# A change to a kernel

A Trainium2 kernel in Tile for eight cores. Each change is traced through the code before it is run; then its result is given, and at the end why.

## The inputs

From the reference program:

~~~python
D_MODEL = 1024
BATCH = 1
SEQ = 1024
DEPTH = 1
CHUNK = 64
CONV_DIM = 512
CONV_WIDTH = 31
SB_HEADS = 8
SB_HEAD_DIM = 64
SB_DIM = SB_HEADS * SB_HEAD_DIM
Q_BLOCK = 128
N_BRANCH = 2
PEER_HEADS = 8
PEER_KEY_DIM = 256
PEER_HALF = PEER_KEY_DIM // 2
N_KEYS = 128
N_EXPERTS = N_KEYS * N_KEYS
PEER_TOPK = 16
TOKEN_BLOCK = 128
LN_EPS = 1e-5
DEEPNORM_ALPHA = (2.0 * DEPTH) ** 0.25
DEEPNORM_BETA = (8.0 * DEPTH) ** -0.25
COL_CONV = 0
COL_Q = COL_CONV + 2 * CONV_DIM
COL_K = COL_Q + SB_DIM
COL_V = COL_K + SB_DIM
COL_GATE = COL_V + SB_DIM
IN_COLS = COL_GATE + N_BRANCH * D_MODEL
kernel_name = "hybrid_conv_stickbreak_peer_deepnorm"
_drawn_inputs = setup_float32
def setup_float32(seed: int = 0) -> dict:
    key = jax.random.key(0)
    ks = jax.random.split(key, 24)
    L, D = DEPTH, D_MODEL
    f32 = jnp.float32
    nrm = lambda k, shape, s: jax.random.normal(k, shape, f32) * s
    x = jax.random.normal(ks[0], (BATCH, SEQ, D), f32)
    w_in = nrm(ks[1], (L, D, IN_COLS), D ** -0.5)
    col_scale = jnp.ones((IN_COLS,), f32).at[COL_V:COL_GATE].set(DEEPNORM_BETA)
    w_in = w_in * col_scale
    b_in = nrm(ks[2], (L, IN_COLS), 0.02)
    conv_w_dw = nrm(ks[3], (L, CONV_WIDTH, CONV_DIM), CONV_WIDTH ** -0.5)
    conv_b_dw = nrm(ks[4], (L, CONV_DIM), 0.02)
    conv_ln_g = 1.0 + nrm(ks[5], (L, CONV_DIM), 0.02)
    conv_ln_b = nrm(ks[6], (L, CONV_DIM), 0.02)
    conv_w_pw2 = nrm(ks[7], (L, CONV_DIM, D), DEEPNORM_BETA * CONV_DIM ** -0.5)
    conv_b_pw2 = nrm(ks[8], (L, D), 0.02)
    sb_w_o = nrm(ks[9], (L, SB_DIM, D), DEEPNORM_BETA * SB_DIM ** -0.5)
    w_out = nrm(ks[10], (L, D, D), DEEPNORM_BETA * D ** -0.5)
    b_out = nrm(ks[11], (L, D), 0.02)
    ln1_g = 1.0 + nrm(ks[12], (L, D), 0.02)
    ln1_b = nrm(ks[13], (L, D), 0.02)
    peer_w_q = nrm(ks[14], (L, D, PEER_HEADS * PEER_KEY_DIM), D ** -0.5)
    peer_keys_1 = nrm(ks[15], (L, PEER_HEADS, N_KEYS, PEER_HALF), PEER_HALF ** -0.5)
    peer_keys_2 = nrm(ks[16], (L, PEER_HEADS, N_KEYS, PEER_HALF), PEER_HALF ** -0.5)
    peer_u = nrm(ks[17], (L, N_EXPERTS, D), D ** -0.5)
    peer_v = nrm(ks[18], (L, N_EXPERTS, D), DEEPNORM_BETA)
    ln2_g = 1.0 + nrm(ks[19], (L, D), 0.02)
    ln2_b = nrm(ks[20], (L, D), 0.02)
    return {"x": x, "w_in": w_in, "b_in": b_in,
            "conv_w_dw": conv_w_dw, "conv_b_dw": conv_b_dw,
            "conv_ln_g": conv_ln_g, "conv_ln_b": conv_ln_b,
            "conv_w_pw2": conv_w_pw2, "conv_b_pw2": conv_b_pw2,
            "sb_w_o": sb_w_o, "w_out": w_out, "b_out": b_out,
            "ln1_g": ln1_g, "ln1_b": ln1_b,
            "peer_w_q": peer_w_q, "peer_keys_1": peer_keys_1, "peer_keys_2": peer_keys_2,
            "peer_u": peer_u, "peer_v": peer_v,
            "ln2_g": ln2_g, "ln2_b": ln2_b}
def setup_float32(seed=0):
    import zlib
    import numpy as np
    out = dict(_drawn_inputs(seed))
    spreads = {}
    factors = {'b_in': 3.204,
     'conv_b_dw': 3.484,
     'conv_ln_g': 4.199,
     'conv_ln_b': 4.323,
     'conv_b_pw2': 2.834,
     'ln2_g': 2.836,
     'ln2_b': 2.949}
    for name, (base, spread) in spreads.items():
        noise = np.random.default_rng([zlib.crc32(name.encode()), seed]).standard_normal(out[name].shape)
        drawn = base * np.exp(spread * noise) if base else spread * noise
        out[name] = __import__('jax').numpy.asarray(drawn.astype(out[name].dtype))
    for name, factor in factors.items():
        out[name] = (out[name] * factor).astype(out[name].dtype)
    return out
def setup_inputs():
    return {k: jnp.asarray(v).astype(jnp.bfloat16) for k, v in setup_float32(0).items()}
~~~

## The kernel

This version passes the check below. Parts that the changes do not touch are left out, as marked.

~~~python
import concourse.bass as bass
from concourse import mybir
from concourse.masks import make_identity
from concourse.kernels.custom_comms.mesh import (
    tile_mesh_allgather_device,
    tile_mesh_alltoall_device,
)
BF = mybir.dt.bfloat16
F32 = mybir.dt.float32
I32 = mybir.dt.int32
ALU = mybir.AluOpType
AF = mybir.ActivationFunctionType
GROUPS = [list(range(8))]
ALPHA = 2.0 ** 0.25
EPS = 1e-5
KB = 1024
CORES = ("core_a", "core_b", "hbm")
def input_shard_spec():
    return {
        "conv_w_dw": (None, None, CORES),
        "conv_b_dw": (None, CORES),
        "peer_u": (None, CORES, None),
        "peer_v": (None, CORES, None),
    }
def kernel(tc, ins, outs):
# ... lines 26 to 30 left out
    arena = tc.alloc_tile_pool(name="arena", bufs=1)
    cst = tc.alloc_tile_pool(name="cst", bufs=1)
    pp = tc.alloc_tile_pool(name="pp", bufs=1, space=bass.MemoryType.PSUM)
    def at(shape, dt, off, name):
        return arena.tile(shape, dt, name=name, offset=off)
    def ps_g(name="pg"):
        return pp.tile([128, 512], F32, name=name, tag="g", bufs=2)
    def ps_o(name="po"):
        return pp.tile([128, 512], F32, name=name, tag="o", bufs=2)
    def ps_z(name="pz"):
        return pp.tile([128, 512], F32, name=name, tag="z", bufs=2)
    def ps_a(name):
        return pp.tile([128, 512], F32, name=name, tag="a", bufs=1)
    def ps_t(shape, name="pt", tag="t"):
        return pp.tile(shape, BF, name=name, tag=tag, bufs={"t": 1, "a": 1, "o": 2, "g": 2}[tag])
    class Region:
        def __init__(self, base, limit):
            self.off, self.limit, self.map = base, limit, {}
        def tile(self, shape, dt, name, bufs=1):
            if name not in self.map:
                n = mybir.dt.size(dt)
                for d in shape[1:]:
                    n *= d
                n = (n + 31) // 32 * 32
                self.map[name] = self.off
                self.off += n * bufs
                assert self.off <= self.limit, (name, self.off / KB)
            return arena.tile(shape, dt, name=name, tag=name, offset=self.map[name], bufs=bufs)
    RA = Region(120 * KB, 157 * KB)
    RT = Region(136 * KB, 157 * KB)
    RR = Region(136 * KB, 157 * KB)
    RP = Region(157 * KB, 165 * KB)
    RB = Region(165 * KB, 190 * KB)
    RS = Region(96 * KB, 120 * KB)
    UT = at([128, 8, 2048], BF, 0, "UT")
# ... lines 66 to 70 left out
    wc = RA.tile([128, 8, 320], BF, name="wc")
# ... lines 72 to 81 left out
    rows = cst.tile([65, 2048], BF, name="rows")
# ... lines 83 to 87 left out
    RE = Region(148 * KB + 512, 157 * KB)
    borow = RE.tile([1, 1024], BF, name="borow")
    nc.gpsimd.dma_start(out=borow[:], in_=ins["b_out"][:, :])
    e0 = cst.tile([65, 128], BF, name="e0")
    e1 = cst.tile([65, 64], BF, name="e1")
    e12 = cst.tile([65, 64], BF, name="e12")
    e2 = cst.tile([65, 512], BF, name="e2")
    for e, ps in ((e0, (0,)), (e1, (32,)), (e12, (32, 64)), (e2, (64,))):
# ... lines 96 to 98 left out
    vecs = cst.tile([64, 128], BF, name="vecs")
# ... lines 100 to 111 left out
    warm = cst.tile([128, 1], F32, name="warm")
# ... lines 113 to 115 left out
    def bulk(dst, src):
        d = nc.sync.dma_start(out=dst, in_=src)
        bulk_dmas.append(d)
        if len(bulk_dmas) > 2:
            tc.add_manual_dep(
                d.ins, bulk_dmas[-3].ins.name,
                mybir.DependencyInfo(mybir.DependencyClass.Sync, mybir.DependencyReason.DATA), reason="bulk load pacing")
    def behind(inst, prev):
        tc.add_manual_dep(
            inst.ins, prev.ins.name,
            mybir.DependencyInfo(mybir.DependencyClass.NoSync, mybir.DependencyReason.DATA), reason="issue order")
    def load_wg():
        for q in range(4):
            for hf in range(2):
                bulk(wgq[q][:, 4 * hf:4 * hf + 4, :], wr[:, 4 * hf:4 * hf + 4, 2560 + 512 * q:2560 + 512 * q + 512])
    def load_proj_w():
        for br, src in ((1, ins["sb_w_o"][0]), (0, ins["conv_w_pw2"][0])):
            sr = src.rearrange("(k p) n -> p k n", p=128)
            for hf in range(2):
                bulk(wpo[br][:, 2 * hf:2 * hf + 2, :], sr[:, 2 * hf:2 * hf + 2, :])
        wor = ins["w_out"][0].rearrange("(k p) n -> p k n", p=128)
        for hf in range(4):
            bulk(wout[:, 2 * hf:2 * hf + 2, :], wor[:, 2 * hf:2 * hf + 2, :])
    def load_wq():
        sr = ins["peer_w_q"][0].rearrange("(k p) c -> p k c", p=128)
        for k in range(8):
            bulk(wq[k][:], sr[:, k])
    ur = ins["peer_u"][0].rearrange("(i p) d -> p i d", p=128)
    ident = cst.tile([128, 128], BF, name="ident")
    make_identity(nc, ident[:])
    maskneg = cst.tile([128, 128], BF, name="maskneg")
    nc.gpsimd.memset(maskneg[:], 0.0)
    nc.gpsimd.affine_select(out=maskneg[:], in_=maskneg[:], pattern=[[-1, 128]], compare_op=ALU.is_gt, fill=-1e30, base=0, channel_multiplier=1)
    iota_i = cst.tile([128, 128], I32, name="iota_i")
    nc.gpsimd.iota(iota_i[:], [[1, 128]], base=0, channel_multiplier=0)
    TCH = 8
    iota_r = cst.tile([128, 128, TCH], BF, name="iota_r")
    nc.gpsimd.iota(iota_r[:], [[1, 128], [0, TCH]], base=0, channel_multiplier=0, allow_small_or_imprecise_dtypes=True)
    ones_c = cst.tile([64, 64], BF, name="ones_c")
    nc.gpsimd.memset(ones_c[:], 1.0 / 512)
    ones_d = cst.tile([128, 128], BF, name="ones_d")
    nc.gpsimd.memset(ones_d[:], 1.0 / 1024)
    sel = cst.tile([128, 4, 64], BF, name="sel")
# ... lines 159 to 169 left out
    vT = cst.tile([128, 64], F32, name="vT")
    vTb = cst.tile([128, 64], BF, name="vTb")
    cgh = cst.tile([64, 16], F32, name="cgh")
    dg = cst.tile([128, 16, 128], BF, name="dg")
    def vectors():
        pt = ps_t([128, 64])
        nc.tensor.transpose(out=pt[:], in_=vecs[:], identity=ident[0:64, 0:64])
        nc.vector.tensor_copy(vT[:], pt[:])
        nc.vector.tensor_copy(vTb[:], pt[:])
        nc.vector.tensor_scalar(out=cgh[:], in0=vT[0:64, 16:32], scalar1=0.5, scalar2=None, op0=ALU.mult)
        idb = ident[0:64, 0:64].unsqueeze(1)
        for pi, po, j0, j1, tap in ((0, 0, 0, 16, 32), (1, 0, 0, 15, 33), (0, 1, 1, 16, 33), (1, 1, 0, 16, 32)):
            n = j1 - j0
            nc.gpsimd.tensor_tensor(
                out=dg[64 * pi:64 * pi + 64, j0:j1, 64 * po:64 * po + 64], in0=idb.to_broadcast([64, n, 64]),
                in1=vTb[0:64, tap:tap + 2 * n - 1:2].unsqueeze(2).to_broadcast([64, n, 64]), op=ALU.mult)
    def xpose8(dst, src_fn, eng, tag="t"):
        p = ps_t([128, 8, 128], tag=tag)
        for k in range(8):
            nc.tensor.transpose(out=p[:, k, :], in_=src_fn(k), identity=ident[:])
        if eng == "v":
            nc.vector.tensor_copy(dst, p[:])
        else:
            nc.scalar.copy(dst, p[:])
    qT = RA.tile([64, 1024], BF, name="qT")
    kT = RA.tile([64, 1024], BF, name="kT")
    vS = RA.tile([128, 8, 64], BF, name="vS")
    nc.gpsimd.memset(dg[64:128, 15, 0:64], 0.0)
    nc.gpsimd.memset(dg[0:64, 0, 64:128], 0.0)
    hT2 = RA.tile([128, 1056], BF, name="hT2")
    nc.gpsimd.memset(hT2[:, 0:30], 0.0)
    nc.gpsimd.memset(hT2[:, 1052:1056], 0.0)
    comb = [RP.tile([128, 512], BF, name=f"comb{c}") for c in range(2)]
    P = [RA.tile([128, 1032], F32, f"P{i}") for i in range(2)]
    for i in range(2):
        nc.gpsimd.memset(P[i][:, 0:1], 1.0)
    def px(n, eng, tag):
        xpose8(xT[:, :, 128 * n:128 * n + 128], lambda k: xsb[:, n, 128 * k:128 * k + 128], eng, tag)
    def proj_qk(c):
        cs = slice(512 * c, 512 * c + 512)
        pq = ps_g("pqk")
        for k in range(8):
            nc.tensor.matmul(pq[:], lhsT=wc[:, k, 128:256], rhs=xT[:, k, cs], start=(k == 0), stop=False)
        nc.tensor.matmul(pq[:], lhsT=rows[:, 128:256], rhs=e2[:], start=False, stop=True)
        nc.vector.tensor_scalar(out=qT[:, cs], in0=pq[0:64, :], scalar1=0.125, scalar2=None, op0=ALU.mult)
        nc.scalar.copy(kT[:, cs], pq[64:128, :])
    def proj_v(c):
        pv = ps_g("pv")
        for b in range(4):
            o = pv[:, 64 * b:64 * b + 64]
            for k in range(8):
                nc.tensor.matmul(o, lhsT=xT[:, k, 512 * c + 128 * b:512 * c + 128 * b + 128], rhs=wc[:, k, 256:320], start=(k == 0), stop=False)
            nc.tensor.matmul(o, lhsT=e2[:, 0:128], rhs=rows[:, 256:320], start=False, stop=True)
        nc.vector.tensor_copy(vS[:, 4 * c:4 * c + 4, :], pv[:, 0:256].rearrange("p (b d) -> p b d", b=4))
    def proj_glu(c):
        cs = slice(512 * c, 512 * c + 512)
        pa = ps_g("pag")
        for k in range(8):
            nc.tensor.matmul(pa[:], lhsT=wc[:, k, 0:128], rhs=xT[:, k, cs], start=(k == 0), stop=False)
        nc.tensor.matmul(pa[:], lhsT=rows[:, 0:128], rhs=e2[:], start=False, stop=True)
        sg = RA.tile([128, 512], F32, name="att", bufs=2)[0:64]
        nc.scalar.activation(out=sg[:], in_=pa[64:128, :], func=AF.Sigmoid)
        nc.vector.tensor_tensor(out=hT2[0:64, 30 + 512 * c:542 + 512 * c], in0=pa[0:64, :], in1=sg[:], op=ALU.mult)
        nc.vector.tensor_tensor(out=hT2[64:128, 29 + 512 * c:541 + 512 * c], in0=pa[0:64, :], in1=sg[:], op=ALU.mult)
    cst_ = {}
    def conv(c, j0, j1):
        if j0 == 0:
            cst_[c] = ps_g("pconv")[:, 0:256]
        pc = cst_[c]
        for j in range(j0, j1):
            o = 512 * c + 2 * j
            nc.tensor.matmul(pc, lhsT=dg[:, j, :], rhs=hT2[:, o:o + 511:2], start=(j == 0), stop=False)
        if j1 == 16:
            nc.tensor.matmul(pc, lhsT=rows[:, 320:448], rhs=e2[:, 0:256], start=False, stop=True)
            for par in range(2):
                nc.scalar.copy(comb[c][0:64, par:512:2], pc[64 * par:64 * par + 64, :])
    ast = {}
    def Z(qb):
        n = 128 * (qb + 1)
        a_rev = RA.tile([128, 1024], F32, "a_rev", bufs=2)
        lq = qT[:, 128 * qb:128 * qb + 128]
        for s in range(0, n, 512):
            w = min(512, n - s)
            last = s + w == n
            z = ps_z("z")
            nc.tensor.matmul(z[:, 0:w], lhsT=lq, rhs=kT[:, s:s + w], start=True, stop=not last)
            if last:
                nc.tensor.matmul(z[:, w - 128:w], lhsT=ident[:], rhs=maskneg[:], start=False, stop=True)
            nc.scalar.activation(out=a_rev[:, n - s - w:n - s][:, ::-1], in_=z[:, 0:w], func=AF.Sigmoid, scale=-1.0)
        ast[qb] = a_rev
    def S(qb):
        n, a_rev = 128 * (qb + 1), ast[qb]
        Pt = P[qb % 2]
        nc.vector.tensor_tensor_scan(out=Pt[:, 1:n + 1], data0=a_rev[:, 0:n], data1=a_rev[:, 0:n], initial=1.0, op0=ALU.mult, op1=ALU.bypass)
        att = RA.tile([128, 1024], BF, name="att", bufs=2)
        nc.vector.tensor_tensor(out=att[:, 0:n][:, ::-1], in0=Pt[:, 0:n], in1=Pt[:, 1:n + 1], op=ALU.subtract)
        ast[qb] = att
    def T(qb):
        att = ast[qb]
        pt = ps_t([128, 8, 128], "patt", "a")
        for b in range(qb + 1):
            nc.tensor.transpose(out=pt[:, b, :], in_=att[:, 128 * b:128 * b + 128], identity=ident[:])
        attT = RA.tile([128, 8, 128], BF, name="attT", bufs=2)
        nc.scalar.copy(attT[:, 0:qb + 1, :], pt[:, 0:qb + 1, :])
        ast[qb] = attT
    def O(qb):
        c, qo, attT = qb // 4, 128 * (qb % 4), ast[qb]
        po = pp.tile([128, 512], F32, name="po", tag="a", bufs=1)
        for b in range(qb + 1):
            nc.tensor.matmul(po[64:128, 0:128], lhsT=vS[:, b, :], rhs=attT[:, b, :], start=(b == 0), stop=(b == qb))
        nc.scalar.copy(comb[c][64:128, qo:qo + 128], po[64:128, 0:128])
    recv = [RP.tile([128, 8, 64], BF, name=f"recv{c}") for c in range(2)]
    def a2a1(c):
        tile_mesh_alltoall_device(tc, recv[c][:], comb[c][:].rearrange("p (s t) -> p s t", s=8), replica_groups=GROUPS)
    xTo = RB.tile([128, 8, 128], BF, name="xTo")
    gT = RB.tile([128, 16, 128], BF, name="gT")
    def own_x():
        xpose8(xTo[:], lambda k: xo[:, 128 * k:128 * k + 128], "a", "o")
    gst = {}
    def gate(m):
        q, mm = m // 4, m % 4
        if mm == 0:
            gst[q] = ps_g("pgate")
        pg = gst[q]
        o = pg[:, 128 * mm:128 * mm + 128]
        for k in range(8):
            nc.tensor.matmul(o, lhsT=wgq[q][:, k, 128 * mm:128 * mm + 128], rhs=xTo[:, k, :], start=(k == 0), stop=False)
        nc.tensor.matmul(o, lhsT=rows[:, 128 * m:128 * m + 128], rhs=e0[:], start=False, stop=True)
        if mm == 3:
            nc.scalar.activation(out=gT[:, 4 * q:4 * q + 4, :], in_=pg[:].rearrange("p (m t) -> p m t", m=4), func=AF.Sigmoid)
    def gate_units(a, b):
        for m in range(a, b):
            gate(m)
    keysT = cst.tile([128, 16, 128], BF, name="keysT")
    kst = []
    def load_keys():
        kraw = at([128, 8, 2, 128], BF, 48 * KB, "kraw")[:]
        bulk(kraw[:, :, 0, :], ins["peer_keys_1"][0].rearrange("h k d -> k h d"))
        bulk(kraw[:, :, 1, :], ins["peer_keys_2"][0].rearrange("h k d -> k h d"))
        kst.append(kraw)
    def keys(q):
        kraw = kst[0]
        xpose8(keysT[:, 8 * q:8 * q + 8, :], lambda k: kraw[:, 4 * q + k // 2, k % 2, :], "a")
    ust = {}
    def load_u(qs):
        for q in qs:
            if q < 3:
                t = RS.tile([128, 4096], BF, "stream", bufs=3)[:].rearrange("p (i d) -> p i d", i=4)
            else:
                t = at([128, 4, 1024], BF, 56 * KB, "u3")[:]
            for hf in range(2):
                bulk(t[:, 2 * hf:2 * hf + 2, :], ur[:, 4 * q + 2 * hf:4 * q + 2 * hf + 2, :])
            ust[q] = t
    def U(i, eng, tag):
        xpose8(UT[:, :, 128 * i:128 * i + 128], lambda k: ust[i // 4][:, i % 4, 128 * k:128 * k + 128], eng, tag)
    rsR = {"c": RB, "1": RB, "2": RR}
    def rsqrt(v, shape, tag):
        y = rsR[tag].tile(shape, F32, name="rs_y" + tag)
        t = rsR[tag].tile(shape, F32, name="rs_t" + tag)
        yi = y[:].bitcast(I32)
        nc.vector.tensor_scalar(out=yi, in0=v.bitcast(I32), scalar1=1, scalar2=None, op0=ALU.arith_shift_right)
        nc.vector.tensor_scalar(out=yi, in0=yi, scalar1=-1.0, scalar2=float(0x5F3759DF), op0=ALU.mult, op1=ALU.add)
        for _ in range(2):
            nc.vector.scalar_tensor_tensor(out=t[:], in0=y[:], scalar=-0.5, in1=y[:], op0=ALU.mult, op1=ALU.mult)
            nc.vector.tensor_tensor(out=t[:], in0=t[:], in1=v, op=ALU.mult)
            nc.vector.scalar_tensor_tensor(out=y[:], in0=t[:], scalar=1.5, in1=y[:], op0=ALU.add, op1=ALU.mult)
        return y
    def bc(ap, n):
        return ap.unsqueeze(1).to_broadcast([ap.shape[0], n, ap.shape[1]])
    def bcl(ap, n):
        return ap.unsqueeze(2).to_broadcast([ap.shape[0], ap.shape[1], n])
    x1hi = [RP.tile([128, 8, 64], BF, name=f"x1hi{c}") for c in range(2)]
    x1lo = [RP.tile([128, 8, 64], BF, name=f"x1lo{c}") for c in range(2)]
    zkeep = {}
    bst = {}
    class Half:
        def __init__(self, c):
            self.c = c
            self.cs = slice(64 * c, 64 * c + 64)
        def f(self, x):
            return RB.tile([128, 8, 64], F32, name=f"f{x}{self.c}")
        def h(self):
            return RB.tile([128, 8, 64], BF, name=f"h1{self.c}", bufs=2)
        def mean_c(self):
            hc = recv[self.c][0:64, :, :]
            pm = ps_o("pm")
            for r in range(8):
                nc.tensor.matmul(pm[0:64, 0:64], lhsT=ones_c[:], rhs=hc[:, r, :], start=(r == 0), stop=(r == 7))
            self.zc = self.f("A")[0:64]
            nc.vector.tensor_tensor(out=self.zc[:], in0=hc, in1=bc(pm[0:64, 0:64], 8), op=ALU.subtract)
            self.sq = self.h()[0:64]
            nc.vector.tensor_tensor(out=self.sq[:], in0=self.zc[:], in1=self.zc[:], op=ALU.mult)
        def var_c(self):
            pv = ps_o("pvar")
            for r in range(8):
                nc.tensor.matmul(pv[0:64, 0:64], lhsT=ones_c[:], rhs=self.sq[:, r, :], start=(r == 0), stop=(r == 7))
            var = RB.tile([64, 64], F32, name="varc")
            nc.vector.tensor_scalar(out=var[:], in0=pv[0:64, 0:64], scalar1=EPS, scalar2=None, op0=ALU.add)
            rs = rsqrt(var[:], [64, 64], "c")
            zc = self.zc
            nc.vector.tensor_tensor(out=zc[:], in0=zc[:], in1=bc(rs[:], 8), op=ALU.mult)
            nc.vector.tensor_tensor(out=zc[:], in0=zc[:], in1=bcl(cgh[:, 0:8], 64), op=ALU.mult)
            nc.vector.tensor_tensor(out=zc[:], in0=zc[:], in1=bcl(cgh[:, 8:16], 64), op=ALU.add)
            th = self.f("B")[0:64]
            nc.scalar.activation(out=th[:], in_=zc[:], func=AF.Tanh)
            self.sc = self.h()[:, 0:4, :]
            for par in range(2):
                nc.vector.scalar_tensor_tensor(
                    out=self.sc[64 * par:64 * par + 64], in0=th[:, par:8:2, :], scalar=1.0, in1=zc[:, par:8:2, :], op0=ALU.add, op1=ALU.mult)
        def heads(self):
            self.ao = RB.tile([128, 4, 64], BF, name=f"ao{self.c}")
            for par in range(2):
                nc.scalar.copy(self.ao[64 * par:64 * par + 64], recv[self.c][64:128, par:8:2, :])
        def py(self, br):
            p = ps_o("py")
            src = self.ao if br else self.sc
            for m in range(8):
                o = p[:, 64 * m:64 * m + 64]
                if br == 0:
                    nc.tensor.matmul(o, lhsT=rows[:, 128 * m:128 * m + 128], rhs=e1[:], start=True, stop=False)
                for k in range(4):
                    nc.tensor.matmul(o, lhsT=wpo[br][:, k, 128 * m:128 * m + 128], rhs=src[:, k, :], start=(br == 1 and k == 0), stop=(k == 3))
            self.p = p
        def gated(self, br):
            t = self.f("D" if br else "A")
            nc.vector.scalar_tensor_tensor(
                out=t[:], in0=self.p[:].rearrange("p (m t) -> p m t", m=8), scalar=1.0 / ALPHA,
                in1=gT[:, 8 * br:8 * br + 8, self.cs], op0=ALU.mult, op1=ALU.mult)
            if br:
                self.t2 = t
            else:
                self.pre = self.h()
                nc.vector.tensor_tensor(out=self.pre[:], in0=t[:], in1=self.t2[:], op=ALU.add)
        def residual(self):
            self.pz = ps_o("pzz")
            for m in range(8):
                o = self.pz[:, 64 * m:64 * m + 64]
                nc.tensor.matmul(o, lhsT=ident[:], rhs=xTo[:, m, self.cs], start=(m == 0), stop=False)
                nc.tensor.matmul(o, lhsT=rows[:, 1024 + 128 * m:1152 + 128 * m], rhs=e12[:], start=False, stop=False)
        def mix(self):
            for m in range(8):
                o = self.pz[:, 64 * m:64 * m + 64]
                for k in range(8):
                    nc.tensor.matmul(o, lhsT=wout[:, k, 128 * m:128 * m + 128], rhs=self.pre[:, k, :], start=False, stop=(m == 7 and k == 7))
            self.pz3 = self.pz[:].rearrange("p (m t) -> p m t", m=8)
            self.zb = self.h()
            nc.scalar.copy(self.zb[:], self.pz3)
        def mean_1(self):
            pm = ps_o("pm1")
            for m in range(8):
                nc.tensor.matmul(pm[:, 0:64], lhsT=ones_d[:], rhs=self.zb[:, m, :], start=(m == 0), stop=(m == 7))
            mean = RB.tile([128, 64], F32, name="mean1")
            nc.vector.tensor_copy(mean[:], pm[:, 0:64])
            self.z1 = self.f("A")
            nc.vector.tensor_tensor(out=self.z1[:], in0=self.pz3, in1=bc(mean[:], 8), op=ALU.subtract)
            self.sq1 = self.h()
            nc.vector.tensor_tensor(out=self.sq1[:], in0=self.z1[:], in1=self.z1[:], op=ALU.mult)
        def var_1(self):
            z1 = self.z1
            pv = ps_o("pv1")
            for m in range(8):
                nc.tensor.matmul(pv[:, 0:64], lhsT=ones_d[:], rhs=self.sq1[:, m, :], start=(m == 0), stop=(m == 7))
            var = RB.tile([128, 64], F32, name="var1")
            nc.vector.tensor_scalar(out=var[:], in0=pv[:, 0:64], scalar1=EPS / ALPHA ** 2, scalar2=None, op0=ALU.add)
            rs = rsqrt(var[:], [128, 64], "1")
            nc.vector.tensor_tensor(out=z1[:], in0=z1[:], in1=bc(rs[:], 8), op=ALU.mult)
            nc.vector.tensor_tensor(out=z1[:], in0=z1[:], in1=bcl(vT[:, 0:8], 64), op=ALU.mult)
            nc.vector.tensor_tensor(out=x1hi[self.c][:], in0=z1[:], in1=bcl(vT[:, 8:16], 64), op=ALU.add)
            zkeep[self.c] = z1
    def residual_lo(c):
        z1 = zkeep[c]
        nc.vector.tensor_tensor(out=z1[:], in0=z1[:], in1=bcl(vT[:, 8:16], 64), op=ALU.add)
        nc.vector.tensor_tensor(out=x1lo[c][:], in0=z1[:], in1=x1hi[c][:], op=ALU.subtract)
    x1all = [at([128, 8, 512], BF, (120 + 8 * c) * KB, f"x1all{c}") for c in range(2)]
    def ag_x1(c):
        tile_mesh_allgather_device(tc, x1all[c][:], x1hi[c][:].rearrange("p k t -> p (k t)"), "R p f -> S p R f", replica_groups=GROUPS)
    wq = [at([128, 2048], BF, (32 + 4 * k) * KB, f"wq{k}") for k in range(8)]
    NC_ = 50
    def topk(c):
        qTb = RT.tile([128, 16, 64], BF, name="qTb")
        qTl = RT.tile([128, 16, 64], BF, name="qTl")
        for hf in range(2):
            pq = ps_a("pq")
            for mm in range(8):
                m = 8 * hf + mm
                for k in range(8):
                    nc.tensor.matmul(pq[:, 64 * mm:64 * mm + 64], lhsT=wq[k][:, 128 * m:128 * m + 128], rhs=x1hi[c][:, k, :], start=(k == 0), stop=(k == 7))
            pq3 = pq[:].rearrange("p (m t) -> p m t", m=8)
            nc.scalar.copy(qTb[:, 8 * hf:8 * hf + 8, :], pq3)
            nc.vector.tensor_tensor(out=qTl[:, 8 * hf:8 * hf + 8, :], in0=pq3, in1=qTb[:, 8 * hf:8 * hf + 8, :], op=ALU.subtract)
        v = []
        for s in range(2):
            ps = ps_a("psc")
            for h in range(8):
                hg, hl = h // 4, h % 4
                nc.tensor.matmul(ps[64 * hg:64 * hg + 64, 128 * hl:128 * hl + 128], lhsT=qTb[:, 2 * h + s, :], rhs=keysT[:, 2 * h + s, :], start=True, stop=False)
                nc.tensor.matmul(ps[64 * hg:64 * hg + 64, 128 * hl:128 * hl + 128], lhsT=qTl[:, 2 * h + s, :], rhs=keysT[:, 2 * h + s, :], start=False, stop=True)
            pk = RT.tile([128, 4, 128], F32, name="pk")
            nc.vector.scalar_tensor_tensor(
                out=pk[:].bitcast(I32), in0=ps[:].bitcast(I32).rearrange("p (h k) -> p h k", h=4), scalar=-128,
                in1=iota_i[:].unsqueeze(1).to_broadcast([128, 4, 128]), op0=ALU.bitwise_and, op1=ALU.bitwise_or)
            vv = RT.tile([128, 4, 16], F32, name=f"vv{s}")
            for hl in range(4):
                tmp = RT.tile([128, 128], F32, name="tmpk", bufs=2)
# ... lines 474 to 477 left out
        ii = RT.tile([128, 2, 4, 16], I32, name="ii")
        fi = RT.tile([128, 2, 4, 16], F32, name="fi")
        for s in range(2):
            nc.vector.tensor_scalar(out=ii[:, s], in0=v[s][:].bitcast(I32), scalar1=127, scalar2=None, op0=ALU.bitwise_and)
            nc.vector.tensor_scalar(out=fi[:, s], in0=ii[:, s], scalar1=float(131072 if s == 0 else 1024), scalar2=None, op0=ALU.mult)
        cs = RT.tile([128, 4, NC_], F32, name="cs")
        ci = RT.tile([128, 4, NC_], F32, name="ci")
# ... lines 485 to 495 left out
        def top16(dst, src, low):
            for hl in range(4):
                tmp = RT.tile([128, NC_], F32, name="tmpc", bufs=2)
                nc.vector.max(out=dst[:, hl, 0:8], in_=src[:, hl, :])
                nc.vector.match_replace(out=tmp[:], in_to_replace=dst[:, hl, 0:8], in_values=src[:, hl, :], imm_value=low)
                nc.vector.max(out=dst[:, hl, 8:16], in_=tmp[:])
        m16 = RT.tile([128, 4, 16], F32, name="m16")
        top16(m16, cs, -3e38)
        d = RT.tile([128, 4, NC_], F32, name="dd")
# ... lines 505 to 508 left out
        mk = RT.tile([128, 4, NC_], F32, name="mk")
        nc.vector.tensor_tensor(out=mk[:], in0=cs[:], in1=m16[:, :, 15:16].to_broadcast([128, 4, NC_]), op=ALU.is_ge)
        nc.vector.tensor_tensor(out=d[:], in0=d[:], in1=mk[:], op=ALU.mult)
        k16 = RT.tile([128, 4, 16], F32, name="k16")
        top16(k16, d, -1.0)
        ki = RT.tile([128, 64], I32, name="ki")
        nc.vector.tensor_copy(ki[:], k16[:].rearrange("p h r -> p (h r)"))
        dec = RT.tile([128, 3, 64], I32, name="dec")
# ... lines 517 to 519 left out
        sel3 = RT.tile([128, 3, 64], BF, name="sel3")
        nc.vector.tensor_copy(sel3[:, 0:2], dec[:, 0:2])
        gf = RT.tile([128, 4, 16], F32, name="gf")
        nc.vector.tensor_copy(gf[:].rearrange("p h r -> p (h r)"), dec[:, 2])
        gs = RT.tile([128, 4], F32, name="gs")
        nc.vector.reduce_sum(out=gs[:], in_=gf[:], axis=mybir.AxisListType.X)
        nc.vector.reciprocal(out=gs[:], in_=gs[:])
        nc.vector.tensor_tensor(out=sel3[:, 2].rearrange("p (h r) -> p h r", h=4), in0=gf[:], in1=bcl(gs[:], 16), op=ALU.mult)
        pt = ps_t([128, 3, 64], "psel")
        for a in range(3):
            for hg in range(2):
                rws = slice(64 * hg, 64 * hg + 64)
                nc.tensor.transpose(out=pt[rws, a, :], in_=sel3[rws, a, :], identity=ident[rws, rws])
        idxT = RT.tile([128, 3, 64], BF, name="idxT", bufs=2)
        nc.scalar.copy(idxT[:], pt[:])
        return idxT
    GTs = [at([128, 8, 1024], BF, 32 * KB, f"GT{c}") for c in range(2)]
    Gsb = [at([128, 128, 64], BF, 48 * KB, f"Gsb{c}") for c in range(2)]
    RO = Region(112 * KB, 120 * KB)
    def build_g(c, idxT):
        for t0 in range(0, 64, TCH):
            ohs = []
            for a in range(2):
                oh = RO.tile([128, 128, TCH], BF, name=f"oh{a}", bufs=2)
                nc.vector.tensor_tensor(out=oh[:], in0=iota_r[:], in1=bc(idxT[:, a, t0:t0 + TCH], 128), op=ALU.is_equal)
                if a == 0:
                    nc.vector.tensor_tensor(out=oh[:], in0=oh[:], in1=bc(idxT[:, 2, t0:t0 + TCH], 128), op=ALU.mult)
                ohs.append(oh)
            for u in range(0, TCH, 4):
                pg = ps_g("pG")
                for t in range(4):
                    nc.tensor.matmul(pg[:, 128 * t:128 * t + 128], lhsT=ohs[1][:, :, u + t], rhs=ohs[0][:, :, u + t], start=True, stop=True)
                nc.scalar.copy(Gsb[c][:, :, t0 + u:t0 + u + 4].rearrange("p i t -> p t i"), pg[:].rearrange("p (t i) -> p t i", t=4))
    def a2a_g(c):
        tile_mesh_alltoall_device(tc, GTs[c][:], Gsb[c][:].rearrange("p (s i) t -> p s (i t)", s=8), replica_groups=GROUPS)
    act = [at([128, 16, 512], BF, 96 * KB, "act0"), at([128, 16, 512], BF, 165 * KB, "act1")]
    def mm1(c, i0=0, i1=16):
        for i in range(i0, i1):
            pa = ps_z("pmm1")
            for k in range(8):
                nc.tensor.matmul(pa[:], lhsT=UT[:, k, 128 * i:128 * i + 128], rhs=x1all[c][:, :, 64 * k:64 * k + 64], start=(k == 0), stop=(k == 7))
            nc.scalar.activation(
                out=act[c][:, i, :].rearrange("p (m r t) -> p r m t", m=4, r=8),
                in_=pa[:].rearrange("p (r m t) -> p r m t", r=8, m=4), func=AF.Gelu)
    def ga(c):
        for i in range(16):
            a = act[c][:, i, :].rearrange("p (m r t) -> p m r t", m=4, r=8)
            g = GTs[c][:, :, 64 * i:64 * i + 64].rearrange("p r (m t) -> p m r t", m=4)
            nc.vector.tensor_tensor(out=a, in0=a, in1=g, op=ALU.mult)
    V = at([128, 16, 1024], BF, 64 * KB, "V")
    def load_v():
        vr = ins["peer_v"][0].rearrange("(i p) d -> p i d", p=128)
        for q in range(4):
            bulk(V[:, 4 * q:4 * q + 4, :], vr[:, 4 * q:4 * q + 4, :])
    redr = {}
    def mm2(c, ms=range(4), hook=None):
        for m in ms:
            red = RR.tile([128, 1024], BF, name="red", bufs=2)
            for hf in range(2):
                po = ps_z("pmm2")
                for i in range(16):
                    lhsT = act[c][:, i, 128 * m:128 * m + 128]
                    nc.tensor.matmul(po[:], lhsT=lhsT, rhs=V[:, i, 512 * hf:512 * hf + 512], start=(i == 0), stop=(i == 15))
                if hf == 0:
                    nc.scalar.mul(red[:, 0:512], po[:], 1.0 / ALPHA)
                    if hook is not None:
                        hook()
                else:
                    nc.scalar.mul(red[:, 512:768], po[:, 0:256], 1.0 / ALPHA)
                    nc.vector.tensor_scalar(out=red[:, 768:1024], in0=po[:, 256:512], scalar1=1.0 / ALPHA, scalar2=None, op0=ALU.mult)
            rr = RR.tile([128, 1024], BF, name="rr", bufs=4)
            tile_mesh_alltoall_device(tc, rr[:], red[:], "R (S p) f -> S (R p) f", {"p": 16}, replica_groups=GROUPS)
            redr[c, m] = rr
    g2 = at([64, 1024], BF, 157 * KB, "g2")
    b2 = at([64, 1024], BF, 159 * KB, "b2")
    def load_ln2():
        nc.sync.dma_start(out=g2[:], in_=ins["ln2_g"][0:1, :].to_broadcast([64, 1024]))
        nc.sync.dma_start(out=b2[:], in_=ins["ln2_b"][0:1, :].to_broadcast([64, 1024]))
    class Final:
        def __init__(self, c, m0, m1, base):
            self.a = c, m0, m1, base
            self.n, self.t0 = 16 * (m1 - m0), 16 * m0
        def sums(self):
            c, m0, m1, _ = self.a
            n, t0 = self.n, self.t0
            self.f = [ps_o("fin") for _ in range(2)]
            for hf in range(2):
                o = self.f[hf]
                for kk in range(4):
                    for part in (x1hi, x1lo):
                        nc.tensor.matmul(o[0:n, 128 * kk:128 * kk + 128], lhsT=part[c][:, 4 * hf + kk, t0:t0 + n], rhs=ident[:], start=(kk == 0 and part is x1hi), stop=False)
            self.st = RR.tile([64, 2, 6], F32, name="st", bufs=2)
            for hf in range(2):
                o = self.f[hf]
                for m in range(m0, m1):
                    nc.tensor.matmul(o[0:n, :], lhsT=sel[:, m, t0:t0 + n], rhs=redr[c, m][:, 512 * hf:512 * hf + 512], start=False, stop=(m == m1 - 1))
                nc.vector.bn_stats(out=self.st[0:n, hf, :], in_=o[0:n, :])
        def norm(self):
            c, m0, m1, base = self.a
            n, t0, st, f = self.n, self.t0, self.st, self.f
            mv = RR.tile([64, 2], F32, name="mv", bufs=2)
            nc.vector.bn_aggr(out=mv[0:n], in_=st[0:n])
            y = RR.tile([64, 1024], F32, name="y")
            yb = RR.tile([64, 1024], BF, name="yb")
            var = RR.tile([64, 1], F32, name="var2")
            nc.vector.tensor_scalar(out=var[0:n], in0=mv[0:n, 1:2], scalar1=EPS / ALPHA ** 2, scalar2=None, op0=ALU.add)
            rs = rsqrt(var[0:n], [n, 1], "2")
            for hf in range(2):
                cols = slice(512 * hf, 512 * hf + 512)
                nc.vector.scalar_tensor_tensor(out=y[0:n, cols], in0=f[hf][0:n, :], scalar=mv[0:n, 0:1], in1=g2[0:n, cols], op0=ALU.subtract, op1=ALU.mult)
            nc.vector.scalar_tensor_tensor(out=yb[0:n], in0=y[0:n], scalar=rs[:], in1=b2[0:n], op0=ALU.mult, op1=ALU.add)
            oall = at([n, 8, 1024], BF, base * KB, f"oall{c}{m0}")
            tile_mesh_allgather_device(tc, oall[:], yb[0:n], "R p f -> S p R f", replica_groups=GROUPS)
            q = 8 * 16 // n if n > 16 else 8
            for r in range(0, 8, q):
                dst = out[0, 512 * c:512 * c + 512, :].rearrange("(r t) d -> t r d", t=64)[t0:t0 + n, r:r + q, :]
                nc.sync.dma_start(out=dst, in_=oall[:, r:r + q, :])
    def final(c, m0, m1, base):
        f = Final(c, m0, m1, base)
        f.sums()
        f.norm()
    boaf = RE.tile([1, 1024], F32, name="boaf")
    boh = RE.tile([1, 1024], BF, name="boh")
    nc.vector.tensor_scalar(out=boaf[:], in0=borow[:], scalar1=1.0 / ALPHA, scalar2=None, op0=ALU.mult)
    nc.vector.tensor_copy(boh[:], boaf[:])
    nc.vector.tensor_copy(rows[32:33, 1024:2048], boh[:])
    nc.vector.tensor_tensor(out=rows[64:65, 1024:2048], in0=boaf[:], in1=boh[:], op=ALU.subtract)
    load_wg()
    load_proj_w()
    b0, b1 = Half(0), Half(1)
    ET = mybir.EngineType
    with tc.manual_schedule(engines={ET.PE, ET.Activation, ET.DVE}):
        for n in range(4):
            px(n, "va"[n % 2], "oto"[n % 3])
        proj_qk(0)
        vectors()
        proj_v(0)
        proj_glu(0)
        Z(0)
        S(0)
        Z(1)
        px(4, "v", "t")
        T(0)
        S(1)
        Z(2)
        px(5, "a", "o")
        O(0)
        T(1)
        S(2)
        Z(3)
        px(6, "v", "t")
        conv(0, 0, 8)
        O(1)
        T(2)
        S(3)
        px(7, "a", "o")
        conv(0, 8, 16)
        O(2)
        own_x()
        T(3)
        proj_qk(1)
        O(3)
        a2a1(0)
        proj_v(1)
        proj_glu(1)
        load_u((3,))
        load_keys()
        load_u((0, 1, 2))
        load_wq()
        gate_units(0, 4)
        b0.mean_c()
        b0.heads()
        gate_units(4, 8)
        b0.var_c()
        b0.py(1)
        gate_units(8, 16)
        Z(4)
        b0.gated(1)
        S(4)
        Z(5)
        b0.py(0)
        conv(1, 0, 8)
# ... lines 702 to 713 left out
        U(14, "a", "g")
        T(5)
        U(15, "a", "t")
        O(5)
        Z(6)
        S(6)
        keys(0)
        U(0, "a", "g")
        Z(7)
        S(7)
        keys(1)
        T(6)
        U(1, "a", "g")
        O(6)
        U(2, "v", "g")
        U(3, "a", "t")
        T(7)
        U(4, "v", "g")
        O(7)
        a2a1(1)
        U(5, "a", "g")
        U(6, "v", "t")
        U(7, "a", "g")
        U(8, "v", "g")
        U(9, "a", "t")
        U(10, "v", "g")
        U(11, "a", "g")
        mm1(0, 0, 1)
        b1.mean_c()
        b1.heads()
        mm1(0, 1, 2)
        b1.var_c()
        b1.py(1)
        b1.gated(1)
        mm1(0, 2, 5)
        b1.py(0)
        b1.residual()
        b1.gated(0)
        mm1(0, 5, 6)
        b1.mix()
        mm1(0, 6, 7)
        b1.mean_1()
        mm1(0, 7, 8)
        b1.var_1()
        ag_x1(1)
    topk_idx = [topk(0)]
    build_g(0, topk_idx[0])
    a2a_g(0)
    residual_lo(0)
    topk_idx.append(topk(1))
    residual_lo(1)
    load_v()
    load_ln2()
    mm1(0, 8, 16)
    build_g(1, topk_idx[1])
    mm1(1)
    ga(0)
    a2a_g(1)
    mm2(0)
    ga(1)
    final(0, 0, 4, 48)
    mm2(1, range(0, 2))
    with tc.manual_schedule(engines={ET.PE, ET.Activation, ET.DVE}):
        fa = Final(1, 0, 2, 0)
        mm2(1, [2], lambda: fa.sums())
        fa.norm()
        fb = Final(1, 2, 3, 16)
        mm2(1, [3], lambda: fb.sums())
        fb.norm()
        fc = Final(1, 3, 4, 32)
        fc.sums()
        fc.norm()
    for p in (pp, cst, arena):
        p.release()
~~~

## The check

Each version is built for the chip and then run in the instruction-level simulator with its race detector on. The run must end, and the outputs must be finite and agree with the reference within bounds. A version can fail by a data race, a semaphore race, a deadlock, NaN or inf, wrong values, a read of memory that it has not written, or a refusal by the build. The simulator fills memory that was never written with NaN and refuses most reads of bytes that still belong to an earlier tile. Tile gives a tile its slot at its first write; tiles of one tag take their slots in the order in which the code first writes them, while other ready work may be reordered; a deadlock over slots is found when the kernel is built.

## Change 1, to the kernel above

~~~diff
--- before.py
+++ after.py
@@ -244,6 +244,7 @@
             for par in range(2):
                 nc.scalar.copy(comb[c][0:64, par:512:2], pc[64 * par:64 * par + 64, :])
     ast = {}
+    sst = {}
     def Z(qb):
         n = 128 * (qb + 1)
         a_rev = RA.tile([128, 1024], F32, "a_rev", bufs=2)
@@ -260,7 +261,7 @@
     def S(qb):
         n, a_rev = 128 * (qb + 1), ast[qb]
         Pt = P[qb % 2]
-        nc.vector.tensor_tensor_scan(out=Pt[:, 1:n + 1], data0=a_rev[:, 0:n], data1=a_rev[:, 0:n], initial=1.0, op0=ALU.mult, op1=ALU.bypass)
+        sst[qb] = nc.vector.tensor_tensor_scan(out=Pt[:, 1:n + 1], data0=a_rev[:, 0:n], data1=a_rev[:, 0:n], initial=1.0, op0=ALU.mult, op1=ALU.bypass)
         att = RA.tile([128, 1024], BF, name="att", bufs=2)
         nc.vector.tensor_tensor(out=att[:, 0:n][:, ::-1], in0=Pt[:, 0:n], in1=Pt[:, 1:n + 1], op=ALU.subtract)
         ast[qb] = att
@@ -323,15 +324,23 @@
     def U(i, eng, tag):
         xpose8(UT[:, :, 128 * i:128 * i + 128], lambda k: ust[i // 4][:, i % 4, 128 * k:128 * k + 128], eng, tag)
     rsR = {"c": RB, "1": RB, "2": RR}
-    def rsqrt(v, shape, tag):
+    def rsqrt(v, shape, tag, between=()):
         y = rsR[tag].tile(shape, F32, name="rs_y" + tag)
         t = rsR[tag].tile(shape, F32, name="rs_t" + tag)
+        between = list(between)
+        def fill():
+            if between:
+                between.pop(0)()
         yi = y[:].bitcast(I32)
         nc.vector.tensor_scalar(out=yi, in0=v.bitcast(I32), scalar1=1, scalar2=None, op0=ALU.arith_shift_right)
+        fill()
         nc.vector.tensor_scalar(out=yi, in0=yi, scalar1=-1.0, scalar2=float(0x5F3759DF), op0=ALU.mult, op1=ALU.add)
+        fill()
         for _ in range(2):
             nc.vector.scalar_tensor_tensor(out=t[:], in0=y[:], scalar=-0.5, in1=y[:], op0=ALU.mult, op1=ALU.mult)
+            fill()
             nc.vector.tensor_tensor(out=t[:], in0=t[:], in1=v, op=ALU.mult)
+            fill()
             nc.vector.scalar_tensor_tensor(out=y[:], in0=t[:], scalar=1.5, in1=y[:], op0=ALU.add, op1=ALU.mult)
         return y
     def bc(ap, n):
@@ -438,7 +447,8 @@
             zkeep[self.c] = z1
     def residual_lo(c):
         z1 = zkeep[c]
-        nc.vector.tensor_tensor(out=z1[:], in0=z1[:], in1=bcl(vT[:, 8:16], 64), op=ALU.add)
+        lo = nc.vector.tensor_tensor(out=z1[:], in0=z1[:], in1=bcl(vT[:, 8:16], 64), op=ALU.add)
+        behind(lo, sst[7])
         nc.vector.tensor_tensor(out=x1lo[c][:], in0=z1[:], in1=x1hi[c][:], op=ALU.subtract)
     x1all = [at([128, 8, 512], BF, (120 + 8 * c) * KB, f"x1all{c}") for c in range(2)]
     def ag_x1(c):
@@ -553,8 +563,8 @@
     def a2a_g(c):
         tile_mesh_alltoall_device(tc, GTs[c][:], Gsb[c][:].rearrange("p (s i) t -> p s (i t)", s=8), replica_groups=GROUPS)
     act = [at([128, 16, 512], BF, 96 * KB, "act0"), at([128, 16, 512], BF, 165 * KB, "act1")]
-    def mm1(c, i0=0, i1=16):
-        for i in range(i0, i1):
+    def mm1(c, units=range(16)):
+        for i in units:
             pa = ps_z("pmm1")
             for k in range(8):
                 nc.tensor.matmul(pa[:], lhsT=UT[:, k, 128 * i:128 * i + 128], rhs=x1all[c][:, :, 64 * k:64 * k + 64], start=(k == 0), stop=(k == 7))
@@ -596,18 +606,22 @@
         nc.sync.dma_start(out=g2[:], in_=ins["ln2_g"][0:1, :].to_broadcast([64, 1024]))
         nc.sync.dma_start(out=b2[:], in_=ins["ln2_b"][0:1, :].to_broadcast([64, 1024]))
     class Final:
-        def __init__(self, c, m0, m1, base):
+        def __init__(self, c, m0, m1, base, ps=ps_o):
+            self.ps = ps
             self.a = c, m0, m1, base
             self.n, self.t0 = 16 * (m1 - m0), 16 * m0
-        def sums(self):
+        def rows_of_x1(self):
             c, m0, m1, _ = self.a
             n, t0 = self.n, self.t0
-            self.f = [ps_o("fin") for _ in range(2)]
+            self.f = [self.ps("fin") for _ in range(2)]
             for hf in range(2):
                 o = self.f[hf]
                 for kk in range(4):
                     for part in (x1hi, x1lo):
                         nc.tensor.matmul(o[0:n, 128 * kk:128 * kk + 128], lhsT=part[c][:, 4 * hf + kk, t0:t0 + n], rhs=ident[:], start=(kk == 0 and part is x1hi), stop=False)
+        def sums(self):
+            c, m0, m1, _ = self.a
+            n, t0 = self.n, self.t0
             self.st = RR.tile([64, 2, 6], F32, name="st", bufs=2)
             for hf in range(2):
                 o = self.f[hf]
@@ -620,14 +634,20 @@
             mv = RR.tile([64, 2], F32, name="mv", bufs=2)
             nc.vector.bn_aggr(out=mv[0:n], in_=st[0:n])
             y = RR.tile([64, 1024], F32, name="y")
-            yb = RR.tile([64, 1024], BF, name="yb")
+            yb = RR.tile([64, 1024], BF, name="yb", bufs=2)
+            def centre(q):
+                cols = slice(256 * q, 256 * q + 256)
+                nc.vector.scalar_tensor_tensor(
+                    out=y[0:n, cols], in0=f[q // 2][0:n, 256 * (q % 2):256 * (q % 2) + 256], scalar=mv[0:n, 0:1],
+                    in1=g2[0:n, cols], op0=ALU.subtract, op1=ALU.mult)
             var = RR.tile([64, 1], F32, name="var2")
             nc.vector.tensor_scalar(out=var[0:n], in0=mv[0:n, 1:2], scalar1=EPS / ALPHA ** 2, scalar2=None, op0=ALU.add)
-            rs = rsqrt(var[0:n], [n, 1], "2")
-            for hf in range(2):
-                cols = slice(512 * hf, 512 * hf + 512)
-                nc.vector.scalar_tensor_tensor(out=y[0:n, cols], in0=f[hf][0:n, :], scalar=mv[0:n, 0:1], in1=g2[0:n, cols], op0=ALU.subtract, op1=ALU.mult)
+            rs = rsqrt(var[0:n], [n, 1], "2", [lambda q=q: centre(q) for q in range(4)])
             nc.vector.scalar_tensor_tensor(out=yb[0:n], in0=y[0:n], scalar=rs[:], in1=b2[0:n], op0=ALU.mult, op1=ALU.add)
+            self.yb = yb
+        def gather(self):
+            c, m0, m1, base = self.a
+            n, t0, yb = self.n, self.t0, self.yb
             oall = at([n, 8, 1024], BF, base * KB, f"oall{c}{m0}")
             tile_mesh_allgather_device(tc, oall[:], yb[0:n], "R p f -> S p R f", replica_groups=GROUPS)
             q = 8 * 16 // n if n > 16 else 8
@@ -636,8 +656,10 @@
                 nc.sync.dma_start(out=dst, in_=oall[:, r:r + q, :])
     def final(c, m0, m1, base):
         f = Final(c, m0, m1, base)
+        f.rows_of_x1()
         f.sums()
         f.norm()
+        f.gather()
     boaf = RE.tile([1, 1024], F32, name="boaf")
     boh = RE.tile([1, 1024], BF, name="boh")
     nc.vector.tensor_scalar(out=boaf[:], in0=borow[:], scalar1=1.0 / ALPHA, scalar2=None, op0=ALU.mult)
@@ -658,41 +680,44 @@
         Z(0)
         S(0)
         Z(1)
+        own_x()
         px(4, "v", "t")
         T(0)
         S(1)
         Z(2)
-        px(5, "a", "o")
+        px(5, "a", "t")
+        gate_units(0, 1)
         O(0)
         T(1)
         S(2)
         Z(3)
         px(6, "v", "t")
+        gate_units(1, 3)
+        O(1)
         conv(0, 0, 8)
-        O(1)
         T(2)
         S(3)
         px(7, "a", "o")
         conv(0, 8, 16)
         O(2)
-        own_x()
+        gate_units(3, 4)
         T(3)
-        proj_qk(1)
+        gate_units(4, 5)
         O(3)
         a2a1(0)
+        proj_qk(1)
         proj_v(1)
-        proj_glu(1)
         load_u((3,))
         load_keys()
         load_u((0, 1, 2))
         load_wq()
-        gate_units(0, 4)
         b0.mean_c()
         b0.heads()
-        gate_units(4, 8)
+        proj_glu(1)
+        gate_units(5, 6)
         b0.var_c()
         b0.py(1)
-        gate_units(8, 16)
+        gate_units(6, 16)
         Z(4)
         b0.gated(1)
         S(4)
@@ -717,8 +742,8 @@
         O(5)
         Z(6)
         S(6)
+        U(0, "a", "g")
         keys(0)
-        U(0, "a", "g")
         Z(7)
         S(7)
         keys(1)
@@ -726,34 +751,37 @@
         U(1, "a", "g")
         O(6)
         U(2, "v", "g")
+        mm1(0, [12])
         U(3, "a", "t")
         T(7)
         U(4, "v", "g")
         O(7)
         a2a1(1)
+        mm1(0, [13])
         U(5, "a", "g")
         U(6, "v", "t")
+        mm1(0, [14])
         U(7, "a", "g")
         U(8, "v", "g")
-        U(9, "a", "t")
-        U(10, "v", "g")
-        U(11, "a", "g")
-        mm1(0, 0, 1)
+        mm1(0, [15])
         b1.mean_c()
         b1.heads()
-        mm1(0, 1, 2)
+        U(9, "a", "t")
+        mm1(0, [0])
+        U(10, "a", "g")
         b1.var_c()
         b1.py(1)
         b1.gated(1)
-        mm1(0, 2, 5)
+        U(11, "a", "g")
+        mm1(0, [1, 2, 3])
         b1.py(0)
         b1.residual()
         b1.gated(0)
-        mm1(0, 5, 6)
+        mm1(0, [4])
         b1.mix()
-        mm1(0, 6, 7)
+        mm1(0, [5])
         b1.mean_1()
-        mm1(0, 7, 8)
+        mm1(0, [6])
         b1.var_1()
         ag_x1(1)
     topk_idx = [topk(0)]
@@ -764,7 +792,7 @@
     residual_lo(1)
     load_v()
     load_ln2()
-    mm1(0, 8, 16)
+    mm1(0, range(7, 12))
     build_g(1, topk_idx[1])
     mm1(1)
     ga(0)
@@ -775,13 +803,23 @@
     mm2(1, range(0, 2))
     with tc.manual_schedule(engines={ET.PE, ET.Activation, ET.DVE}):
         fa = Final(1, 0, 2, 0)
-        mm2(1, [2], lambda: fa.sums())
-        fa.norm()
         fb = Final(1, 2, 3, 16)
-        mm2(1, [3], lambda: fb.sums())
-        fb.norm()
-        fc = Final(1, 3, 4, 32)
+        fc = Final(1, 3, 4, 32, ps_g)
+        def hook_a():
+            fa.rows_of_x1()
+            fa.sums()
+            fa.norm()
+        def hook_b():
+            fb.rows_of_x1()
+            fb.sums()
+            fb.norm()
+            fc.rows_of_x1()
+        mm2(1, [2], hook_a)
+        fa.gather()
+        mm2(1, [3], hook_b)
+        fb.gather()
         fc.sums()
         fc.norm()
+        fc.gather()
     for p in (pp, cst, arena):
         p.release()
~~~

### Trace

1. The hunks, in diff order.
 - `sst`: S(qb) stores its scan instruction. No buffer changes.
 - `rsqrt` takes `between`, run after its early instructions.
 - `residual_lo`: `behind(lo, sst[7])`, a NoSync edge between two DVE instructions.
 - `mm1(c, units)`: any list of units i; PSUM tag z, target `act[c][:, i, :]`.
 - `Final` is split into rows_of_x1, sums, norm and gather; `ps` selects tag o or g; yb gets 2 slots; y is centred in four 256-column pieces.
 - Manual order, first part: own_x and gates 0 to 4 come earlier; proj_qk(1) comes after a2a1(0); proj_glu(1) comes after the load calls and b0.heads.
 - keys(0) and U(0) swap.
 - Units 12 to 15 of mm1(0) go between the U calls, units 0 to 6 later, and 7 to 11 outside the block.
 - Tail: the hooks now run norm, and fc uses tag g.

2. `rsqrt` and norm. Does every `centre` run? `fill()` follows instructions 1 and 2, then two per loop trip: the fourth call falls in trip 0, so q=0..3 are all popped before the `yb` line reads y. Columns are 256q..256q+255, from `f[q // 2]` at 0 or 256. Each piece has one PSUM input, f; g2 and mv are in SBUF. This closes.

3. Space in RR (136 to 157 KB, 21504 bytes): red 4096, rr 8192, st 128, mv 64, y 4096, yb 4096, var2 32, rs_y2 and rs_t2 64. The sum is 20768, below the limit, so the `assert` holds.

4. Tail order. hook_a runs inside mm2(1,[2]) after half 0 and reads redr[1,0] and redr[1,1], both already made. hook_b reads redr[1,2], made by the previous call. fb takes the two o slots after fa's last `centre` read. fc takes the two g slots, last used by build_g. The third yb reuses fa's slot after `fa.gather()`, which is emitted earlier. No cycle is found here.

5. `behind(lo, sst[7])`: S(7) is traced earlier and is on the same engine, so the edge points backward. This closes.

6. g slots in the first part. Gate 0 opens pgate q=0, then conv(0,0,8) opens pconv: two slots, both held. No other `ps_g` comes before conv(0,8,16) and gate 3 finish them. Gate 4 opens q=1, held until gate 7. Meanwhile pqk, pv and pag follow one another through the other slot, each evacuated before the next. With slots taken from what is free, this works. Each gate finishes its group before another starts in that bank, so the `has_written` clearing of a new start does no harm: per the Trainium skill's PSUM page it clears bits and leaves data.

7. Tag att: glu(0), S(0)..S(3), glu(1), S(4) keeps its old order. Tag a: T and O alternate as before. The o and t uses are evacuated one by one. The places of xo, xsb, xT and wgq are in left-out lines, so nothing is concluded about them.

8. proj_glu(1) after `load_wq()`: a load into bytes of a live tile waits, which does no harm while that tile's release needs nothing behind the load. The passing code shows this: wq[4] at 48 KB is emitted before keys(0) reads kraw, also at 48 KB. Nothing PE needs before proj_glu(1) is visible behind those loads.

9. mm1(0,[12]) after U(2): is its input ready? x1all[0] occupies 120 to 128 KB, over wc (5120 bytes at 120 KB), qT (125 to 127) and kT (127 to 129). Z(7), their last reader, precedes it. The gather itself and U(12), U(13) are in left-out lines, which the earlier passing order also needed. The input side gives no fault.

10. Where does mm1(0,[12]) write? The Gelu writes `act[0][:, 12, :]`, with act0 = `at([128, 16, 512], BF, 96 * KB, "act0")`: 16 × 1024 bytes, 96 to 112 KB. Unit 12 lands at 108 to 109 KB. `RS = Region(96 * KB, 120 * KB)` holds "stream" with bufs=3: slots at 96, 104 and 112 KB, 8192 bytes each. act0 therefore covers two of the three stream slots, and unit 12 lies in the slot at 104 KB. The three stream tiles are ust[0] (U 0..3), ust[1] (U 4..7) and ust[2] (U 8..11).

11. What is still live there? Before, the first act0 write, mm1(0,0,1), came after U(11), when all three were finished. Now mm1(0,[12]) stands after U(2): ust[0] still owes U(3), ust[1] owes U(4..7), ust[2] owes U(8..11). Whichever two lie under act0, at least one is ust[1] or ust[2]; in order of first write they are ust[0] and ust[1]. act0's first write is this Gelu on ACT, so it must wait for the release of ust[1], after U(7)'s transposes on PE.

12. Can PE reach U(7) without this Gelu? The block fixes program order on PE, Activation and DVE. PE order after the unit-12 matmuls: U(3), T(7), U(4), O(7), then unit 13, U(5), U(6), unit 14, U(7). O(7) reads attT, written by `nc.scalar.copy(attT[:, 0:qb + 1, :], pt[:, 0:qb + 1, :])` in T(7). That copy is on ACT behind the Gelu, as is U(3)'s "a" copy. So the Gelu waits for U(7), U(7) waits behind O(7) on PE, O(7) waits for the attT copy, and the copy waits behind the Gelu. This is a closed cycle.

13. Does byte-exact tracking escape it? Unit 12's bytes at 108 to 109 KB are the third row of the 104 KB slot: i=6 of ust[1], read at U(6). U(6) is also after O(7) on PE, so the cycle stands. No engine outside the manual three can break it, since release needs PE transposes.

14. Weighing. The tail, the spaces and the g slots close. Steps 10 to 13 give a circular wait fixed by printed offsets and the fixed order of two engines, certain on every schedule. Were the write not held back, U(6) would instead transpose Gelu output, but overlapping arena tiles wait for release, as step 8 shows. The forecast is a deadlock over the bytes of act0 and the stream tiles, most likely found when the kernel is built.

Verdict before the run: it deadlocks (chance of passing: 5 in 100).

### Result

The version deadlocked.

~~~text
concourse.bass_interp.DeadlockException: Deadlock detected!
Tile g2_265 (needed by I-2479, InstDMACopy from kernel.py::606) is waiting for a slot of tag 'offset=160768 bytes=2048 bufs=1 align_bytes=32' of pool 'arena' (bufs=1); live tiles on the bytes of that tag's free slots: comb1_234.
Tile V_264 (needed by I-2476, InstDMACopy from kernel.py::117) is waiting for a slot of tag 'offset=65536 bytes=32768 bufs=1 align_bytes=32' of pool 'arena' (bufs=1); live tiles on the bytes of that tag's free slots: wout_117, wpo0_118, wpo1_119.
Tile b2_266 (needed by I-2480, InstDMACopy from kernel.py::607) is waiting for a slot of tag 'offset=162816 bytes=2048 bufs=1 align_bytes=32' of pool 'arena' (bufs=1); live tiles on the bytes of that tag's free slots: recv1_240.
Tile act0_262 (needed by I-1259, InstActivation from kernel.py::571) is waiting for a slot of tag 'offset=98304 bytes=16384 bufs=1 align_bytes=32' of pool 'arena' (bufs=1); live tiles on the bytes of that tag's free slots: stream_663.
If tiles on the same bytes must be live at the same time, give one of them other bytes, for example with offset= or a larger ring window.
Core 0, ins I-1269, InstTensorCopy from kernel.py::193 deadlocked waiting for instruction I-1259, InstActivation from kernel.py::571 to start in instruction I-1269
Core 0, ins I-1280, InstTensorCopy from kernel.py::274 deadlocked waiting for instruction I-1269, InstTensorCopy from kernel.py::193 to start in instruction I-1280
Core 0, ins I-1292, InstMatmult from kernel.py::280 deadlocked waiting for instruction I-1280, InstTensorCopy from kernel.py::274 to complete in instruction I-1292
Core 0, ins I-1293, InstMatmult from kernel.py::280 deadlocked waiting for instruction I-1280, InstTensorCopy from kernel.py::274 to complete in instruction I-1293
Core 0, ins I-1293, InstMatmult from kernel.py::280 deadlocked waiting for instruction I-1292, InstMatmult from kernel.py::280 to start in instruction I-1293
[cut]
~~~

## Trying a fix

Steps 10 to 13 found this: act0_262 (98304, 16384 bytes) waits for stream_663, so the Gelu I-1259 holds U(3)'s copy I-1269, T(7)'s copy I-1280 and O(7)'s matmuls. The first act0 write must follow U(7); units 13 and 14 move too. The message is cut.

~~~diff
--- before.py
+++ after.py
@@ -752,5 +752,4 @@
         O(6)
         U(2, "v", "g")
-        mm1(0, [12])
         U(3, "a", "t")
         T(7)
@@ -758,11 +757,10 @@
         O(7)
         a2a1(1)
-        mm1(0, [13])
         U(5, "a", "g")
         U(6, "v", "t")
-        mm1(0, [14])
         U(7, "a", "g")
+        mm1(0, [12])
         U(8, "v", "g")
-        mm1(0, [15])
+        mm1(0, [13, 14, 15])
         b1.mean_c()
         b1.heads()
~~~

U(3) and U(7) now precede the first act0 write on PE, so ust[0] and ust[1] can be released. Only one stream tile was named, while ust[1] and ust[2] were both unfinished, so one of them lies at 112 KB; by order of first write likely ust[2]. If it is ust[1], the wait closes again at U(11). All 16 units still run once. The tail, unreached so far, is the other risk; its spaces and slots close. Chance of passing: 84 in 100.

The patched version deadlocked.

~~~text
concourse.bass_interp.DeadlockException: Deadlock detected!
Tile V_264 (needed by I-2476, InstDMACopy from kernel.py::117) is waiting for a slot of tag 'offset=65536 bytes=32768 bufs=1 align_bytes=32' of pool 'arena' (bufs=1); live tiles on the bytes of that tag's free slots: wout_117, wpo0_118, wpo1_119.
Tile b2_266 (needed by I-2480, InstDMACopy from kernel.py::607) is waiting for a slot of tag 'offset=162816 bytes=2048 bufs=1 align_bytes=32' of pool 'arena' (bufs=1); live tiles on the bytes of that tag's free slots: recv1_240.
Tile act0_262 (needed by I-1336, InstActivation from kernel.py::571) is waiting for a slot of tag 'offset=98304 bytes=16384 bufs=1 align_bytes=32' of pool 'arena' (bufs=1); live tiles on the bytes of that tag's free slots: stream_663.
[cut]
~~~

### A second try, on top of the first

The first try named the right fault, but its patch fell short. The Gelu has moved from I-1259 to I-1336 and the wait of g2_265 is gone, yet act0_262 (98304, 16384 bytes) still waits for stream_663. On PE, U(3) and U(7) now precede it, so ust[0] and ust[1] can be released. The stream tile left under act0 is therefore likely ust[2], at 104 KB. It is read until U(11), which the change put behind b1.gated(1); its copies "a" queue on ACT behind the Gelu of unit 12, and PE stands behind those copies. The waits of V_264 and b2_266 lie downstream, and the rest is cut. Every act0 write has to follow U(11), as in the passing kernel. That depends on no slot order; mm1(0,[13, 14, 15]) and mm1(0,[0]) need it too.

~~~diff
--- before.py
+++ after.py
@@ -760,16 +760,15 @@
         U(6, "v", "t")
         U(7, "a", "g")
-        mm1(0, [12])
         U(8, "v", "g")
-        mm1(0, [13, 14, 15])
+        U(9, "a", "t")
+        U(10, "a", "g")
+        U(11, "a", "g")
+        mm1(0, [12, 13, 14, 15])
         b1.mean_c()
         b1.heads()
-        U(9, "a", "t")
         mm1(0, [0])
-        U(10, "a", "g")
         b1.var_c()
         b1.py(1)
         b1.gated(1)
-        U(11, "a", "g")
         mm1(0, [1, 2, 3])
         b1.py(0)
~~~

All twelve U calls that read stream tiles now precede the first Gelu into act0 on PE, so whichever slots act0 covers can be released. No U copy stands behind that Gelu. Units 12 to 15, 0 to 6 and 7 to 11 each still run once, and the z, g and t slots are evacuated in turn. What remains is the tail that no run has reached: PSUM slots for fc and 20768 of 21504 bytes in RR, both counted as closing. Chance of passing: 88 in 100.

The patched version passed the check.

The pass confirms the order: with every U(0) to U(11) before the first write, `act0` gets its bytes; the patched version was not run on a chip. The patch cures the fault and gives up units 12 to 15 between the U calls, and U(9) to U(11) among b1's stages. An alternative is `act0` as two 8 KB tiles; the one over the stream slot read until U(11) would still have to wait for it.

- "The first act0 write must follow U(7)" is too weak: its run still deadlocked; for one 16 KB tile the bound is U(11).
- The first forecast guessed "likely ust[2]" at 112 KB from slot order, which left-out lines may govern; its run points to `ust[1]` there.
- "PE stands behind those copies" is false: tag z has two slots, so PE stops sooner, at unit 14.
- "at 104 KB" is not shown: `ust[2]` may lie at 96 or at 104 KB, and the patch does not depend on which.

## Why change 1 failed

A tile's first write waits for every live tile on its bytes, whichever slice it writes; the messages, which name the whole 16384 bytes, agree with this. `act0` is one tile over the stream slots at 96 and 104 KB, so both have to be free.

The failing version's run named one stream tile while `ust[1]` and `ust[2]` both had U calls to come, so only one of them lay under `act0`. The first try put U(3) and U(7) ahead of the write, and the same tile was still live. It is therefore likely `ust[2]`, not `ust[1]` as step 11 has it, and its last reader is U(11).

The cycle of step 12 keeps its form, with U(11) in place of U(7): PE cannot pass O(7), whose `attT` copy queues behind the Gelu. After the first try, O(7) was ahead and the z slots closed the cycle instead.

Before the change, `mm1(0, 0, 1)` came after U(11), so slot order did not matter.

On a chip. The build stops while the instructions are being ordered, so no program exists and nothing reaches a chip.

The trace in hindsight. Steps 10 and 12 decided it, and the verdict was right.

Step 11 gives the order of first write as proof that `ust[0]` and `ust[1]` lie under `act0`. The first try's run contradicts this: the second tile there is likely `ust[2]`. Its "must wait for the release of ust[1]", and step 12's "the Gelu waits for U(7)", are therefore false as well: the wait is for U(11). Step 13 and the U(6) of step 14 then name the wrong row: the bytes of unit 12 belong to i=10 if `ust[2]` lies at 104 KB, and to i=2 of `ust[0]`, already read, if it lies at 96 KB. So step 13 does not show that byte-exact tracking would deadlock too. The deadlock did not turn on it, since the whole tile waits, but a repair built on step 11 failed.

Step 9 calls Z(7) "their last reader" of wc, qT and kT. The last printed reader of wc is `proj_glu(1)`, also earlier, so nothing turned on it.

Recounted and right: unit 12 at 108 to 109 KB, RR 20768 of 21504 bytes, and four fills by loop trip 0. Steps 7 and 9 rested partly on left-out lines.

The doubt in step 14 is settled: the write waits for release. The tail of step 4 and the g slots of step 6, kept unchanged in the patched version, passed with it.

To carry over. When a manual order moves the first write to a tile placed over older tiles, check the whole tile's byte range, not the slice written, against every tile still to be read, and follow whether those reads stand behind that write on the fixed engines. Where the slot of an older tile is not printed, order the write after the readers of all of them.
